# A change to a kernel

A Trainium2 kernel in raw Bass. Each change is traced through the code before it is run; then its result is given, and at the end why.

## The inputs

From the reference program:

~~~python
D_MODEL = 1024
BATCH = 1
SEQ = 512
DEPTH = 2
N_EVEN = (DEPTH + 1) // 2
N_ODD = DEPTH // 2
D_A = D_MODEL // 2
D_B = D_MODEL // 2
CONV_A = 31
CONV_B = 3
D_IN_EVEN = 2 * D_A + 3 * D_B
D_RNN = D_MODEL
RNN_BLOCK = 256
RNN_HEADS = D_RNN // RNN_BLOCK
CONV_C = 4
LRU_C = 8.0
N_EXPERTS = 16
N_EXPERT_GROUPS = 4
EXPERTS_PER_GROUP = N_EXPERTS // N_EXPERT_GROUPS
TOP_K = 2
D_EXPERT = D_MODEL
MOE_BLOCK = 128
LN_EPS = 1e-5
ALPHA = (2.0 * DEPTH) ** 0.25
BETA = (8.0 * DEPTH) ** -0.25
HEAD_DIM = 64
SWA_HEADS = 8
SWA_KV_HEADS = 2
SWA_WINDOW = 128
SWA_BLOCK = SWA_WINDOW
RWKV_HEADS = 8
RWKV_DIM = RWKV_HEADS * HEAD_DIM
RWKV_W_LORA = 64
RWKV_A_LORA = 64
RWKV_G_LORA = 128
RWKV_GN_EPS = 64e-5
NSA_HEADS = 16
NSA_KV_HEADS = 4
CMP_LEN = 32
CMP_STRIDE = 16
CMP_HIDDEN = 256
SEL_LEN = 64
N_SEL = 8
NSA_WINDOW = 256
NSA_QBLOCK = 64
N_BRANCH = 3
D_FF = 2816
CONV_WIDTH = 3
NORM_EPS = 1e-6
N_EVEN_2 = (DEPTH + 1) // 2
N_ODD_2 = DEPTH // 2
SWA_Q_COLS = SWA_HEADS * HEAD_DIM
def setup_inputs(seed=0):
    out = dict(first_inputs(seed))
    for name, value in second_inputs(seed + 1).items():
        if name != "x":
            out[name + "_2"] = value
    return out
def setup_inputs(seed=0):
    import zlib
    import numpy as np
    out = dict(_drawn_inputs(seed))
    spreads = {}
    factors = {'odd_b_gate_a': 7.403,
     'odd_b_gate_x': 7.023,
     'swa_sinks_2': 2.866,
     'rwkv_ln_b_2': 6.418,
     'nsa_cmp_pos_k_2': 8.0,
     'ffn_conv_b_2': 6.941}
    for name, (base, spread) in spreads.items():
        noise = np.random.default_rng([zlib.crc32(name.encode()), seed]).standard_normal(out[name].shape)
        drawn = base * np.exp(spread * noise) if base else spread * noise
        out[name] = __import__('jax').numpy.asarray(drawn.astype(out[name].dtype))
    for name, factor in factors.items():
        out[name] = (out[name] * factor).astype(out[name].dtype)
    return out
~~~

## The kernel

This version passes the check below. Parts that the changes do not touch are left out, as marked.

~~~python
import numpy as np
from contextlib import ExitStack
import concourse.bass as bass
# ... lines 4 to 9 stand in the diff
ALPHA = float((2.0 * 2) ** 0.25)
NB = 24
CDEC = -float(np.exp(-0.5))
NEG = -1e30
GUARD = -1e20
RING = 6
# ... lines 16 to 25 left out
    out, at = {}, 0
# ... lines 27 to 34 left out
def nsa_head(pos):
    t, half = pos // 2, pos % 2
    return (2 * (t // 4) + half) * 4 + t % 4
# ... lines 38 to 69 left out
        for half in range(2):
# ... lines 71 to 74 left out
        for half in range(2):
# ... lines 76 to 83 left out
def nsa_slope(h):
    return float(np.float32(2.0 ** (-(h + 1) / 2)))
# ... lines 86 to 99 left out
def chain(*streams):
    for g in streams:
        yield from g
class Lane:
# ... lines 104 to 106 left out
        self.items = []
        self.into = self.items
        self.seen = {}
    def now(self):
        return (self.sem, self.n)
    def wait(self, *toks):
        for sem, v in flat(toks):
            if v > self.seen.get(id(sem), 0):
                self.seen[id(sem)] = v
                self.into.append(("w", sem, v))
    def do(self, fn, *toks, inc=True):
        self.wait(*toks)
        if self.link and self.n:
            self.wait(self.now())
        if inc:
            self.n += 1
        self.into.append(("i", fn, (self.sem, 1) if inc else None))
        return self.now()
# ... lines 125 to 127 left out
        self.into = []
        self.items.append(("if", block, nblk, self.into))
    def end_if(self):
        self.into = self.items
    def play(self, e):
        def run(items, really):
            for it in items:
                if it[0] == "w":
                    e.wait_ge(it[1], it[2])
                elif it[0] == "i":
                    if really:
                        ins = it[1](e)
                        if it[2]:
                            ins.then_inc(*it[2])
                    elif it[2]:
                        (e.sem_inc(*it[2]) if it[2][1] == 16 else e.drain().then_inc(*it[2]))
# ... lines 144 to 149 left out
class Dmas:
    def __init__(self, lane, sems):
        self.lane, self.sems, self.i = lane, sems, 0
    def go(self, fn, *toks):
        k = len(self.sems)
        sem, prev = self.sems[self.i % k], 16 * (self.i // k)
        self.i += 1
        if prev:
            self.lane.wait((sem, prev))
        self.lane.wait(*toks)
        self.lane.into.append(("i", fn, (sem, 16)))
        return (sem, prev + 16)
    def copy(self, out, in_, *toks):
        return self.go(lambda e: e.dma_start(out, in_), *toks)
    def last(self):
        k = len(self.sems)
        return [(s, 16 * ((self.i - j + k - 1) // k)) for j, s in enumerate(self.sems) if self.i > j]
def build(nc, D, out, stop=99):
    ctx = ExitStack()
    with ctx:
        def sb(name, shape, dt=F32):
# ... lines 171 to 179 stand in the diff
        CS = sb("CS", [128, NCST])
        PR = sb("PR", [128, NPRM])
        SM = sb("SM", [128, 960])
        SI = sb("SI", [128, 64], I32)
        ps_t = [ctx.enter_context(nc.psum_tensor(f"P{i}", [128, 512], F32)) for i in range(8)]
        PS = [t[:, :] for t in ps_t]
        xd = [nc.dram_tensor(f"xd{i}", [512, 1024], F32).ap() for i in range(2)]
        yd = [nc.dram_tensor(f"yd{i}", [NB * 128, 1024], F32).ap() for i in range(2)]
        V = Lane(sem("s_v"), True)
        A = Lane(sem("s_a"), True)
        P = Lane(sem("s_p"), True)
        T = Lane(sem("s_t"), False)
        S = Lane(sem("s_s"), False)
        SD = Dmas(S, [sem(f"s_sd{i}") for i in range(24)])
        PD = Dmas(P, [sem(f"s_pd{i}") for i in range(16)])
        AD = Dmas(A, [sem(f"s_ad{i}") for i in range(8)])
        def cst(name):
            o, n = CO[name]
            return CS[:, o:o + n]
        def prm(name, i=None):
            o, n = PO[name]
            return PR[:, o:o + n] if i is None else PR[:, o + i:o + i + 1]
        def ar(off, *shape):
            n = int(np.prod(shape))
            v = AR[:, off:off + n]
            if len(shape) == 2:
                v = v.rearrange("p (a b) -> p a b", a=shape[0])
            if len(shape) == 3:
                v = v.rearrange("p (a b c) -> p a b c", a=shape[0], b=shape[1])
            return v
        class Small:
            at = 0
        def small(*shape):
            n = int(np.prod(shape))
            v = SM[:, Small.at:Small.at + n]
            Small.at += n
            assert Small.at <= 960
            if len(shape) == 2:
                v = v.rearrange("p (a b) -> p a b", a=shape[0])
            if len(shape) == 3:
                v = v.rearrange("p (a b c) -> p a b c", a=shape[0], b=shape[1])
            return v
        ident, ones = cst("ident"), cst("ones")
        def vts(o, a, s1, s2, op0, op1, *w):
            if op1 is None:
                return V.do(lambda e: e.tensor_scalar(o, a, s1, None, op0), *w)
            return V.do(lambda e: e.tensor_scalar(o, a, s1, s2, op0, op1), *w)
        def vtt(o, a, b, op, *w):
            return V.do(lambda e: e.tensor_tensor(o, a, b, op), *w)
        def vstt(o, a, s, b, op0, op1, *w):
            return V.do(lambda e: e.scalar_tensor_tensor(o, a, s, b, op0, op1), *w)
        def vcp(o, a, *w):
            return V.do(lambda e: e.tensor_copy(o, a), *w)
# ... lines 233 to 238 left out
        def act(o, a, f, *w, bias=None, scale=None, acc=None):
            kw = {}
            if bias is not None:
                kw["bias"] = bias
            if scale is not None:
                kw["scale"] = scale
            if acc is not None:
                kw["accum_out"] = acc
            return A.do(lambda e: e.activation(o, a, f, **kw), *w)
        def pe(o, pairs, *w, first=True, last=True):
            T.wait(*w)
            n = len(pairs)
            for i, (l, r) in enumerate(pairs):
                st, sp = first and i == 0, last and i == n - 1
                def mm(e, l=l, r=r, st=st, sp=sp):
                    return e.matmul(o, l, r, start=st, stop=sp, skip_group_check=True)
                T.do(mm, inc=(i == n - 1))
            return T.now()
        def tr(o, a, *w):
            k = a.shape[0]
            return T.do(lambda e: e.transpose(o, a, ident[0:k, 0:k]), *w)
        MUL, ADD, SUB, MAX = ALU.mult, ALU.add, ALU.subtract, ALU.max
        class Banks:
# ... lines 262 to 265 left out
            def __setitem__(self, b, toks):
                assert b not in self.idle
                self.readers[b] = toks
                self.idle.append(b)
        bfree = Banks()
# ... lines 271 to 279 stand in the diff
            s = take()
            toks = [SD.copy(dst(W[s]), sr, wfree[s]) for dst, sr in parts]
            return s, toks
        def chunk(w, c0, n=512, rows=slice(0, 1024)):
# ... lines 284 to 290 stand in the diff
        boot_t = list(boot)
        for lane in (V, A, P):
            lane.wait(boot)
        V.wait(x_tok)
        A.wait(x_tok)
        gb_free = [None]
        def gains(rows):
            w = [V.now(), T.now(), gb_free[0]]
            return [PD.copy(GB[:, i, 0:r.shape[-1]], r.partition_broadcast(128), w)
                    for i, r in enumerate(rows)]
        into = {"kind": None, "toks": []}
# ... lines 302 to 308 stand in the diff
            a = act(rstd2[:, t:t + 1], ss[:, t, 0:1], ACT.Sqrt, bias=cst("eps6"), scale=1.0 / 1024)
            vrec(rstd2[:, t:t + 1], rstd2[:, t:t + 1], a)
            vts(h, X[:, t, :], rstd2[:, t:t + 1], None, MUL, None)
        def xpose(t, toks):
# ... lines 313 to 319 stand in the diff
                T.wait(toks, bfree[b], boot_t)
# ... lines 321 to 334 stand in the diff
        def taken():
            toks, into["toks"] = into["toks"], []
            return toks
        def colproj(s, st, xt, j, n=128):
            b = bk()
            tk = pe(PS[b][0:n, :], [(W[s][:, k, j:j + n], XT[:, k, :]) for k in range(8)], st, xt, bfree[b])
            return b, tk
# ... lines 342 to 369 left out
        def finish():
            tk = SD.copy(out.rearrange("(t p) d -> p t d", p=128), X[:, :, :], V.now())
            for lane in (S,):
                lane.wait(tk, SD.last(), PD.last(), AD.last())
        def conv_mixer():
            apad, bb, pp = ar(0, 4, 542), ar(2168, 4, 512), ar(4216, 4, 514)
            O = ar(6272, 8, 512)
            gt = gains([D["ln1_g"][0:1, :], D["ln1_b"][0:1, :]])
# ... lines 378 to 387 stand in the diff
                        e = act(TMP[:, j, 0:512], PS[b], ACT.Sigmoid, tk)
                        vtt(apad[:, j, 30:542], apad[:, j, 30:542], TMP[:, j, 0:512], MUL, e)
                    elif c == 2:
                        e = act(bb[:, j, :], PS[b], ACT.Copy, tk)
                    elif c == 3:
                        e = act(pp[:, j, 2:514], PS[b], ACT.Copy, tk)
# ... lines 394 to 406 stand in the diff
            sq = []
            for j in range(4):
# ... lines 409 to 460 left out
        gate = small(2, 4)
# ... lines 462 to 465 left out
        def ranks(o, v, n, *w):
            g, q = ar(0, n, 4, 4), ar(256, n, 4, 4)
            hi = v.unsqueeze(2).broadcast_to([128, n, 4, 4])
            lo = v.unsqueeze(3).broadcast_to([128, n, 4, 4])
# ... lines 470 to 475 left out
        def moe(l):
            xw = [AD.copy(xd[l].rearrange("(t p) d -> p t d", p=128), X[:, :, :], V.now())]
            gt = gains([D["ln2_g"][l:l + 1, :], D["ln2_b"][l:l + 1, :]])
# ... lines 479 to 484 stand in the diff
                tk = pe(PS[b][:, t * 16:t * 16 + 16],
                        [(XT[:, k, t * 128:t * 128 + 128], wr[:, k, :]) for k in range(8)], xt, wt)
# ... lines 487 to 594 left out
                    def go(e, b=b, s=s, w=w, c0=c0):
                        ex = e.value_load(SI[0:1, 36 + b:37 + b], min_val=0, max_val=15)
                        v = w[bass.ds(ex, 1), :, c0:c0 + 512].rearrange("e (k p) n -> p (e k) n", p=128)
                        return e.dma_start(W[s][:, :, :], v)
# ... lines 599 to 657 left out
            A.wait(V.now())
            V.wait(A.now())
# ... lines 660 to 670 left out
                    gather(b + 2)
                hT_t[b], flip_h[b] = flip(b, hh, hh_t[b], hT, T.now())
# ... lines 673 to 678 stand in the diff
            gu = {}
            for t in range(4):
# ... lines 681 to 692 left out
        def rglru_mixer():
# ... lines 694 to 711 left out
            vts(u, z, 8.0, None, MUL, None)
# ... lines 713 to 722 stand in the diff
                        n = (c - 2) * 4 + j
# ... lines 724 to 726 left out
                        o = XH[:, n, :]
# ... lines 728 to 734 stand in the diff
            wg = [W[s][:, 4 * i:4 * i + 4, :].rearrange("p a (b n) -> p (a b) n", b=2) for i in range(2)]
            ot = []
            T.wait(V.now(), st)
            for n in range(8):
                h, q = n // 2, n % 2
                tks = []
# ... lines 741 to 762 left out
        def ttr(o, a, m, slope, acc, *w):
            return V.do(lambda e: e.tensor_tensor_reduce(o, a, m, slope, GUARD, ADD, MAX, acc), *w)
        def hybrid():
            xt = taken()
            O, qT, kT, vS = ar(0, 8, 512), ar(4096, 4, 512), ar(6144, 512), ar(6656, 4, 128)
            sm, PT = ar(7168, 8, 256), ar(9216, 2, 512)
            lo12, lo13 = ar(10240, 512), ar(10752, 512)
            gt = gains([D["mix_post_g_2"][0:1, :]])
# ... lines 771 to 793 stand in the diff
                        bfree[b] = [act(kT, PS[b], ACT.Copy, tk)]
                    else:
# ... lines 796 to 799 left out
                        d = (r8(0, 0)[:, m, :] if m < 4 else r8(0, 1)[:, m - 4, :] if m < 8 else
# ... lines 801 to 810 stand in the diff
                k0 = 128 * (i + 1) - kn
                mk = cst("swam")[:, 256 - kn:256]
                for t2 in range(2):
                    for half in range(2):
                        pr = slice(64 * half, 64 * half + 64)
# ... lines 816 to 821 left out
                        for q in range(2):
                            pos = 2 * (2 * t2 + q) + half
# ... lines 824 to 838 left out
                T.wait(bfree[bo])
# ... lines 840 to 869 left out
                yield
# ... lines 871 to 877 stand in the diff
            V.wait(free_s)
            A.wait(free_s)
# ... lines 880 to 949 left out
            V.wait(T.now(), A.now())
            A.wait(T.now(), V.now())
            vset(Sm, 0.0)
            vset(S0, 0.0)
            T.wait(V.now(), A.now())
# ... lines 955 to 1129 left out
        def conv_ffn(l):
            xt = taken()
            gt = gains([D["ffn_post_g_2"][l:l + 1, :]])
            h = ar(0, 22, 512)
            vset(TMP[:, :, 0:2], 0.0, A.now())
# ... lines 1135 to 1147 stand in the diff
                    bfree[bg] = [e]
                    q = f"fcw{l}"
                    vts(o, x[:, 0:512], prm(q, n * 3), prm(f"fcb{l}", n), MUL, ADD, e, gdone.get(n - 2))
# ... lines 1151 to 1159 stand in the diff
            for n in range(2):
                sl = [load([(lambda t, q=q: t[:, 0:min(8, 22 - 8 * q), :],
# ... lines 1162 to 1172 left out
                for s, _ in sl:
                    wfree[s] = [T.now()]
            xpose(3, done)
# ... lines 1176 to 1182 stand in the diff
            O, qT, ksT, kwT = ar(0, 8, 512), ar(4096, 8, 512), ar(8192, 2, 512), ar(9216, 2, 512)
            vs = ar(10240, 4, 256)
            gl = GB[:, 1, 0:192].rearrange("p (t n) -> p t n", t=4)
            kcm = GB[:, 1, 192:316].rearrange("p (g c) -> p g c", g=4)
            vcm = GB[:, 1, 316:572]
            w2 = GB[:, 1, 572:828].rearrange("p (a k n) -> p a k n", a=2, k=2)
            w2t = [PD.copy(w2[:, i, :, :], D[f"nsa_cmp_w2_{q}_2"].rearrange("(k p) n -> p k n", p=128), V.now(), A.now())
# ... lines 1190 to 1220 stand in the diff
            for i, q in enumerate("kv"):
                s, st = w1s[i]
                w1 = W[s][:, :, :].rearrange("p a (b n) -> p (a b) n", b=2)
                V.wait(T.now())
                A.wait(T.now())
                for f in range(2):
                    fs = slice(f * 128, f * 128 + 128)
                    b = bk()
                    T.wait(bfree[b], st, kvt)
# ... lines 1230 to 1244 left out
                else:
                    for g in range(4):
# ... lines 1247 to 1394 stand in the diff
            stop = start + 1
# ... lines 1396 to 1401 stand in the diff
        for i in range(start, min(stop, 8)):
            into["kind"] = kinds[i + 1]
# ... lines 1404 to 1407 left out
        def _(e):
            S.play(e)
        @block.gpsimd
        def _(e):
            P.play(e)
        @block.scalar
        def _(e):
# ... lines 1415 to 1432 left out
    parts = {
        "adw": taps(a["even_a_dw"][0]), "adb": col(a["even_a_dw_b"]), "alg": col(a["even_a_ln_g"]),
        "alb": col(a["even_a_ln_b"]), "bdw": taps(a["even_b_dw"][0]), "cdw": taps(a["odd_c_dw"][0]),
        "cdb": col(a["odd_c_dw_b"]), "bga": col(a["odd_b_gate_a"]), "bgx": col(a["odd_b_gate_x"]),
        "lam": col(a["odd_lam"]), "mu": col(a["rwkv_mu_2"]), "w0": col(a["rwkv_w0_2"]), "a0": col(a["rwkv_a0_2"]),
        "kk": col(a["rwkv_k_k_2"]), "ka": col(a["rwkv_k_a_2"]), "rk": col(a["rwkv_r_k_2"]),
# ... lines 1439 to 1471 left out
    D = {k: nc.dram_tensor(f"in_{k}", list(v.shape), mybir.dt.from_np(v.dtype), kind="ExternalInput").ap()
         for k, v in arrays.items()}
# ... lines 1474 to 1483 left out
~~~

## The check

Each version is built for the chip and then run in the instruction-level simulator with its race detector on. The run must end, and the outputs must be finite and agree with the reference within bounds. A version can fail by a data race, a semaphore race, a deadlock, NaN or inf, wrong values, a read of memory that it has not written, or a refusal by the build. The simulator fills memory that was never written with NaN and refuses most reads of bytes that still belong to an earlier tile.

## Change 1, to the kernel above

~~~diff
--- before.py
+++ after.py
@@ -4,6 +4,7 @@
 from concourse import mybir
 F32 = mybir.dt.float32
 I32 = mybir.dt.int32
+F32R = mybir.dt.float32r
 ALU = mybir.AluOpType
 ACT = mybir.ActivationFunctionType
 AX = mybir.AxisListType.X
@@ -171,9 +172,13 @@
             return ctx.enter_context(nc.sbuf_tensor(name, shape, dt))
         def sem(name):
             return ctx.enter_context(nc.semaphore(name))
+        def twice(name, shape):
+            with nc.sbuf_tensor(name, shape, F32) as plain:
+                pass
+            return plain, ctx.enter_context(nc.sbuf_tensor(name + "r", shape, F32R))
         X = sb("X", [128, 4, 1024])
-        XT = sb("XT", [128, 8, 512])
-        W = [sb(f"W{i}", [128, 8, 512]) for i in range(RING)]
+        XT, XTR = twice("XT", [128, 8, 512])
+        W, WR = zip(*[twice(f"W{i}", [128, 8, 512]) for i in range(RING)])
         AR = sb("AR", [128, 11520])
         GB = sb("GB", [128, 2, 1024])
         TMP = sb("TMP", [128, 4, 520])
@@ -271,9 +276,11 @@
         def bk():
             return bfree.idle.pop(0)
         wfree = [[] for _ in range(RING)]
-        wturn = [0]
+        wturn, nring = [0], [4]
+        def ring(n):
+            wturn[0], nring[0] = 0, n
         def take():
-            s = wturn[0] % RING
+            s = wturn[0] % nring[0]
             wturn[0] += 1
             return s
         def load(parts):
@@ -284,7 +291,55 @@
             v = w[rows, c0:c0 + n].rearrange("(k p) n -> p k n", p=128)
             kk = v.shape[1]
             return load([(lambda t: t[:, 0:kk, 0:n], v)])
-        xt_tok = [SD.copy(XT[:, :, :], D["xT"])]
+        XTR, XLR = XTR[:, :, :], WR[5][:, :, :]
+        xparts = [XTR, XLR]
+        HB, HBR = [[w[:, 4 * i:4 * i + 4, :].rearrange("p a (b n) -> p (a b) n", b=2) for i in range(2)]
+                   for w in (W[4], WR[4])]
+        def stream(chunks):
+            items = [(ld, o, n, i == 0, i == len(cols) - 1) for ld, cols in chunks for i, (o, n) in enumerate(cols)]
+            read = [wfree[4], wfree[4]]
+            made, cur = {}, [None]
+            def split(i):
+                if i >= len(items):
+                    return
+                ld, o, n, new, _ = items[i]
+                if new:
+                    cur[0] = ld()
+                s, st = cur[0]
+                raw, lo = W[s][:, :, o:o + n], WR[s][:, :, o:o + n]
+                hi = HBR[i % 2][:, :, 0:n]
+                a = act(hi, raw, ACT.Copy, st, read[i % 2])
+                v = vtt(lo, raw, HB[i % 2][:, :, 0:n], SUB, a)
+                made[i] = (s, hi, lo, v)
+            split(0)
+            for i in range(len(items)):
+                split(i + 1)
+                s, hi, lo, v = made.pop(i)
+                yield hi, lo, v
+                read[i % 2] = [T.now()]
+                if items[i][4]:
+                    wfree[s] = [T.now()]
+            wfree[4] = [T.now()]
+        def three(w, j, n=128, ts=None):
+            hi, lo, _ = w
+            xh, xl = xparts
+            out = []
+            for k in range(8):
+                wh, wl = hi[:, k, j:j + n], lo[:, k, j:j + n]
+                ts_ = slice(0, 512) if ts is None else ts
+                h, l = xh[:, k, ts_], xl[:, k, ts_]
+                out += [(wh, h), (wh, l), (wl, h)] if ts is None else [(h, wh), (h, wl), (l, wh)]
+            return out
+        def colproj3(w, xt, j):
+            b = bk()
+            return b, pe(PS[b], three(w, j), w[2], xt, bfree[b])
+        def cols(w, c0, n=512, widths=(256, 256)):
+            at, o = [], 0
+            for q in widths:
+                at.append((o, q))
+                o += q
+            return (lambda: chunk(w, c0, n)), at
+        xt_tok = [SD.copy(XT[:, 4 * i:4 * i + 4, :], D["xT"][:, 4 * i:4 * i + 4, :]) for i in range(2)]
         first = [chunk(D["even_w_in"], 0)]
         boot = [SD.copy(PR[:, :], D["prm"]), SD.copy(CS[:, :], D["cst"])]
         x_tok = [SD.copy(X[:, :, :], D["x"].rearrange("(t p) d -> p t d", p=128))]
@@ -302,7 +357,7 @@
         H = [GB[:, 1, :], TMP[:, :, :].rearrange("p a b -> p (a b)")[:, 1024:2048]]
         h_read = [None, None]
         def prepare(t):
-            if into["kind"] in (None, "plain"):
+            if into["kind"] in (None, "plain", "split"):
                 return
             h = H[t % 2]
             act(h, X[:, t, :], ACT.Square, V.now(), h_read[t % 2], acc=ss[:, t, 0:1])
@@ -313,7 +368,7 @@
             kind = into["kind"]
             if kind is None:
                 return
-            source = X[:, t, :] if kind == "plain" else H[t % 2]
+            source = X[:, t, :] if kind in ("plain", "split") else H[t % 2]
             ts = slice(t * 128, t * 128 + 128)
             for q in range(2):
                 b = bk()
@@ -321,14 +376,20 @@
                 for k in range(4):
                     kk = 4 * q + k
                     d = tr(PS[b][:, k * 128:k * 128 + 128], source[:, kk * 128:kk * 128 + 128])
+                ks, p4 = slice(4 * q, 4 * q + 4), PS[b].rearrange("p (k n) -> p k n", k=4)
                 if kind == "plain":
-                    o, p_ = XT[:, 4 * q:4 * q + 4, ts], PS[b].rearrange("p (k n) -> p k n", k=4)
-                    e = act(o, p_, ACT.Copy, d) if q == 0 else vcp(o, p_, d)
+                    o = XT[:, ks, ts]
+                    e = act(o, p4, ACT.Copy, d) if q == 0 else vcp(o, p4, d)
+                elif kind == "split":
+                    e = act(XTR[:, ks, ts], p4, ACT.Copy, d)
+                    e = vtt(XLR[:, ks, ts], p4, XT[:, ks, ts], SUB, e, wfree[5])
                 else:
                     for k in range(4):
                         kk = 4 * q + k
-                        o, p_, g = XT[:, kk, ts], PS[b][:, k * 128:k * 128 + 128], prm(kind, kk)
-                        e = act(o, p_, ACT.Copy, d, scale=g) if q == 0 else vts(o, p_, g, None, MUL, None, d)
+                        e = act(XTR[:, kk, ts], p4[:, k, :], ACT.Copy, d, scale=prm(kind, kk))
+                    for k in range(4):
+                        kk = 4 * q + k
+                        e = vstt(XLR[:, kk, ts], p4[:, k, :], prm(kind, kk), XT[:, kk, ts], MUL, SUB, e, wfree[5])
                 bfree[b] = [e]
                 into["toks"].append(e)
             h_read[t % 2] = d
@@ -378,10 +439,43 @@
             vset(apad[:, :, 0:30], 0.0)
             zt = vset(pp[:, :, 0:2], 0.0)
             A.wait(zt)
-            for c in range(5):
-                s, st = first[0] if c == 0 else chunk(D["even_w_in"], c * 512)
-                for j in range(4):
-                    b, tk = colproj(s, st, xt_tok, j * 128)
+            def vconv(j):
+                vts(O[:, j, :], apad[:, j, 0:512], prm("adw", j * 31), prm("adb", j), MUL, ADD)
+                for i in range(1, 31):
+                    vstt(O[:, j, :], apad[:, j, i:i + 512], prm("adw", j * 31 + i), O[:, j, :], MUL, ADD)
+                    if i % TAPS == 0:
+                        yield
+            tap = [ar(10368, 512), ar(10880, 512)]
+            tap_read = [None, None]
+            def pconv(j, e):
+                o = O[:, j, :]
+                a = act(o, apad[:, j, 0:512], ACT.Identity, e, scale=prm("adw", j * 31), bias=prm("adb", j))
+                for i in range(1, 31):
+                    u = i % 2
+                    a = act(tap[u], apad[:, j, i:i + 512], ACT.Copy, tap_read[u], scale=prm("adw", j * 31 + i))
+                    tap_read[u] = P.do(lambda e, u=u: e.tensor_tensor(o, o, tap[u], ADD), a)
+                    if i % PTAPS == 0:
+                        yield
+            TAPS, PTAPS = 6, 3
+            taps = []
+            xparts[:] = [XLR, XTR]
+            for k in range(8):
+                a = act(XLR[:, k, :], XT[:, k, :], ACT.Copy, xt_tok[k // 4])
+                e = vtt(XTR[:, k, :], XT[:, k, :], W[5][:, k, :], SUB, a)
+            xt = [e]
+            second = []
+            def one():
+                second.append(chunk(D["even_w_in"], 512))
+                return second[0]
+            ws = stream([((lambda: first[0]), [(0, 256)]), (one, [(0, 256)]), ((lambda: first[0]), [(256, 256)]),
+                         ((lambda: second[0]), [(256, 256)])] +
+                        [cols(D["even_w_in"], c * 512) for c in range(2, 5)])
+            order = [(0, (0, 1)), (1, (0, 1)), (0, (2, 3)), (1, (2, 3))] + [(c, (0, 1, 2, 3)) for c in (2, 3, 4)]
+            for c, js in order:
+                for j in js:
+                    if j % 2 == 0:
+                        w = next(ws)
+                    b, tk = colproj3(w, xt, (j % 2) * 128)
                     if c == 0:
                         e = act(apad[:, j, 30:542], PS[b], ACT.Copy, tk)
                     elif c == 1:
@@ -394,13 +488,19 @@
                     else:
                         e = vtt(pp[:, j, 2:514], pp[:, j, 2:514], PS[b], MUL, tk, A.now())
                     bfree[b] = [e]
-                wfree[s] = [T.now()]
-                if c == 1:
-                    for j in range(4):
-                        vts(O[:, j, :], apad[:, j, 0:512], prm("adw", j * 31), prm("adb", j), MUL, ADD)
-                        for i in range(1, 31):
-                            vstt(O[:, j, :], apad[:, j, i:i + 512], prm("adw", j * 31 + i), O[:, j, :], MUL, ADD)
-                    conv_done = V.now()
+                    if c == 1 and j == 1:
+                        taps += [pconv(0, V.now()), vconv(1)]
+                    if c == 1 and j == 3:
+                        taps[1] = chain(taps[1], vconv(2), vconv(3))
+                    for g in taps:
+                        next(g, None)
+            next(ws, None)
+            for g in taps:
+                for _ in g:
+                    pass
+            conv_done = [V.now(), P.now()]
+            wfree[5] = [T.now()]
+            xparts[:] = [XTR, XLR]
             T.wait(boot_t)
             b = bk()
             tk = pe(PS[b], [(cst("o512"), O[:, j, :]) for j in range(4)], conv_done, bfree[b])
@@ -479,6 +579,7 @@
             wr = ar(10240, 8, 16)
             wt = PD.copy(wr, D["w_router"].rearrange("(k p) n -> p k n", p=128), V.now(), T.now(), A.now())
             xt = taken()
+            ring(6)
             b = bk()
             T.wait(bfree[b])
             for t in range(4):
@@ -673,6 +774,7 @@
             down(NB - 1)
             for i in range(8):
                 bfree[i] = free[i]
+            ring(4)
             yg = [ar(1024 * i, 1024) for i in range(4)]
             spare = H[:]
             H[:] = [ar(4096, 1024), ar(5120, 1024)]
@@ -713,10 +815,12 @@
             sp_t = vts(z, z, -8.0, None, MUL, None)
             A.wait(sp_t)
             vset(TMP[:, :, 0:3], 0.0, A.now())
+            ws = stream([cols(D["odd_w_in"], c * 512) for c in range(4)])
             for c in range(4):
-                s, st = chunk(D["odd_w_in"], c * 512)
                 for j in range(4):
-                    b, tk = colproj(s, st, xt, j * 128)
+                    if j % 2 == 0:
+                        w = next(ws)
+                    b, tk = colproj3(w, xt, (j % 2) * 128)
                     if c < 2:
                         bfree[b] = [act(Y[:, c * 4 + j, :], PS[b], ACT.Gelu_apprx_tanh, tk, V.now())]
                     else:
@@ -728,7 +832,8 @@
                         vts(o, x[:, 0:512], prm("cdw", n * 4), prm("cdb", n), MUL, ADD, e)
                         for i in range(1, 4):
                             vstt(o, x[:, i:i + 512], prm("cdw", n * 4 + i), o, MUL, ADD)
-                wfree[s] = [T.now()]
+            next(ws, None)
+            wfree[5] = [T.now()]
             s, st = load([(lambda t, i=i: t[:, 4 * i:4 * i + 4, :].rearrange("p a (b n) -> p (a b) n", b=2),
                            D[w].rearrange("h (k p) n -> p (h k) n", p=128))
                           for i, w in enumerate(("odd_w_gate_a", "odd_w_gate_x"))])
@@ -771,23 +876,25 @@
             lt = [PD.copy(GB[:, 1, 0:512], D["w2a2"], V.now(), A.now()),
                   PD.copy(GB[:, 1, 512:1024], D["rwkv_g2_2"])]
             w2a2, g2 = GB[:, 1, 0:512], GB[:, 1, 512:1024]
-            ws = [chunk(D["hy_w_in_2"], c * 512) for c in range(5)]
-            sl = [take()]
+            ring(3)
+            ws = stream([cols(D["hy_w_in_2"], c * 512) for c in range(5)])
+            sl = [3, 2, 0, 1, 4, 5]
             vset(TMP[:, :, 0:1], 0.0, A.now())
             hold = {}
             def r8(i, half):
                 return W[sl[i]][:, 4 * half:4 * half + 4, :]
             for n in range(20):
-                s, st = ws[n // 4]
+                if n % 2 == 0:
+                    w = next(ws)
                 if n == 5:
                     b = bk()
                     T.wait(bfree[b])
                     for t in range(4):
                         tk = pe(PS[b][:, t * 128:t * 128 + 128],
-                                [(XT[:, k, t * 128:t * 128 + 128], W[s][:, k, 128:256]) for k in range(8)], st, xt)
+                                three(w, 128, 128, slice(t * 128, t * 128 + 128)), w[2], xt)
                     bfree[b] = [act(vS, PS[b].rearrange("p (t n) -> p t n", t=4), ACT.Copy, tk, T.now())]
                 else:
-                    b, tk = colproj(s, st, xt, (n % 4) * 128)
+                    b, tk = colproj3(w, xt, (n % 2) * 128)
                     if n < 4:
                         bfree[b] = [act(qT[:, n, :], PS[b], ACT.Copy, tk, scale=cst("qswa")[:, n:n + 1])]
                     elif n == 4:
@@ -801,10 +908,9 @@
                              r8(1, 0)[:, m - 8, :] if m < 12 else lo12 if m == 12 else lo13)
                         vtt(d, x[:, 0:512], x[:, 1:513], SUB, e, wfree[sl[0]], wfree[sl[1]] if m >= 8 else None)
                         zt = vstt(d, d, prm("mu", m), x[:, 1:513], MUL, ADD)
-                if n % 4 == 3:
-                    wfree[s] = [T.now()]
-                    if n // 4 in (0, 1, 2):
-                        sl.append(take())
+            next(ws, None)
+            wfree[5] = [T.now()]
+            ring(4)
             qk_t = [A.now()]
             def swa(i):
                 kn = 128 * min(i + 1, 2)
@@ -871,7 +977,6 @@
                 bfree[b] = [act(O[:, 0:4, i * 128:i * 128 + 128], PS[b].rearrange("p (t n) -> p t n", t=4),
                                 ACT.Copy, tk)]
             sm_read, pt_read, os_read = [None], [None, None], [None]
-            sl += [take(), take()]
             r, k, v, g = r8(0, 0), r8(0, 1), r8(1, 0), r8(1, 1)
             kap, bt, Vt, ms = r8(2, 0), r8(2, 1), r8(3, 0), r8(3, 1)
             free_s = [wfree[sl[q]] for q in (1, 2, 3, 4, 5)]
@@ -1135,13 +1240,16 @@
             V.wait(xt)
             w = D["ffn_w_up_2"][l]
             wv = w.rearrange("(k p) n -> p k n", p=128)
+            ws = stream([((lambda c=c: load([(lambda t, i=i: t[:, :, 256 * i:256 * i + 256],
+                                              wv[:, :, 2816 * i + 256 * c:2816 * i + 256 * c + 256])
+                                             for i in range(2)])), [(0, 256), (256, 256)]) for c in range(11)])
             for c in range(11):
-                s, st = load([(lambda t, i=i: t[:, :, 256 * i:256 * i + 256],
-                               wv[:, :, 2816 * i + 256 * c:2816 * i + 256 * c + 256]) for i in range(2)])
+                wg = next(ws)
+                gate = [colproj3(wg, xt, j * 128) for j in range(2)]
+                wv_ = next(ws)
                 for j in range(2):
                     n = 2 * c + j
-                    bg, tg = colproj(s, st, xt, j * 128)
-                    bv, tv = colproj(s, st, xt, 256 + j * 128)
+                    bg, tg = gate[j]
                     x = TMP[:, n % 2, 0:514]
                     o = TMP[:, 2 + n % 2, 0:512]
                     e = act(x[:, 2:514], PS[bg], ACT.Copy, tg, cdone.get(n - 2))
@@ -1151,9 +1259,11 @@
                     vstt(o, x[:, 1:513], prm(q, n * 3 + 1), o, MUL, ADD)
                     cdone[n] = vstt(o, x[:, 2:514], prm(q, n * 3 + 2), o, MUL, ADD)
                     gdone[n] = act(h[:, n, :], o, ACT.Gelu_apprx_tanh, cdone[n])
+                    bv, tv = colproj3(wv_, xt, j * 128)
                     e = vtt(h[:, n, :], h[:, n, :], PS[bv], MUL, gdone[n], tv)
                     bfree[bv] = [e]
-                wfree[s] = [T.now()]
+            next(ws, None)
+            wfree[5] = [T.now()]
             ht = [V.now()]
             wd = D["ffn_w_down_2"][l].rearrange("(k p) n -> p k n", p=128)
             bs, done = {}, None
@@ -1176,7 +1286,7 @@
             cdone.clear()
             gdone.clear()
         cdone, gdone = {}, {}
-        mx3, l3 = small(2, 3), small(2, 3)
+        mx3, l3 = small(3, 6), small(3, 6)
         def nsa():
             xt = taken()
             gt = gains([D["mix_post_g_2"][1:2, :]])
@@ -1190,31 +1300,30 @@
                    for i, q in enumerate("kv")]
             w = D["nsa_w_in_2"]
             V.wait(xt)
-            for c in range(2):
-                s, st = chunk(w, c * 512)
-                for j in range(4):
-                    b, tk = colproj(s, st, xt, j * 128)
-                    n = 4 * c + j
-                    bfree[b] = [act(qT[:, n, :], PS[b], ACT.Copy, tk, scale=cst("qnsa")[:, n:n + 1])]
-                wfree[s] = [T.now()]
-            s, st = chunk(w, 1024)
+            ws = stream([cols(w, 0), cols(w, 512), cols(w, 1024), cols(w, 1536),
+                         cols(w, 2560, 48, (48,)), cols(w, 2048)])
+            for n in range(8):
+                if n % 2 == 0:
+                    wp = next(ws)
+                b, tk = colproj3(wp, xt, (n % 2) * 128)
+                bfree[b] = [act(qT[:, n, :], PS[b], ACT.Copy, tk, scale=cst("qnsa")[:, n:n + 1])]
             w1s = [load([(lambda t: t[:, :, :].rearrange("p a (b n) -> p (a b) n", b=2),
                           D[f"nsa_cmp_w1_{q}_2"].rearrange("(k p) n -> p k n", p=128))]) for q in "kv"]
-            sa = take()
-            kv2 = [W[sa][:, 4 * i:4 * i + 4, :] for i in range(2)]
-            V.wait(wfree[sa])
-            A.wait(wfree[sa])
+            kv2 = [ar(2048 * q, 4, 512) for q in range(2)]
             for i in range(2):
-                for g in range(4):
-                    b = bk()
-                    T.wait(bfree[b], st, xt)
+                wp = next(ws)
+                for j in range(2):
+                    b, tk = colproj3(wp, xt, j * 128)
                     for half in range(2):
-                        tk = pe(PS[b][64 * half:64 * half + 64, :],
-                                [(W[s][:, k, 256 * i + 64 * g:256 * i + 64 * g + 64], XT[:, k, :]) for k in range(8)])
-                    e = act(kv2[i][0:64, g, :], PS[b][0:64, :], ACT.Copy, tk)
-                    e2 = vcp(kv2[i][64:128, g, 0:511], PS[b][64:128, 1:512], tk)
-                    bfree[b] = [e, e2]
-            wfree[s] = [T.now()]
+                        g, p_ = 2 * j + half, PS[b][64 * half:64 * half + 64, :]
+                        o0, o1, p1 = kv2[i][0:64, g, :], kv2[i][64:128, g, 0:511], p_[:, 1:512]
+                        if half == 0:
+                            act(o0, p_, ACT.Copy, tk)
+                            act(o1, p1, ACT.Copy)
+                        else:
+                            vcp(o0, p_, tk)
+                            vcp(o1, p1)
+                    bfree[b] = [A.now(), V.now()]
             kvt = [A.now(), V.now()]
             hid = TMP[:, :, :].rearrange("p a b -> p (a b)")[:, 0:248].rearrange("p (f n) -> p f n", f=2)
             pb_ = small(2)
@@ -1247,148 +1356,152 @@
                         tk = pe(PS[b][0:31, g * 64:g * 64 + 64],
                                 [(hid[:, f, g * 31:g * 31 + 31], w2[:, 1, f, :]) for f in range(2)])
                     bfree[b] = [act(vcm[0:31, :], PS[b][0:31, 0:256], ACT.Copy, tk)]
-            wfree[sa] = [T.now()]
-            s, st = chunk(w, 1536)
-            s_b = [None]
-            for j in range(2):
-                b, tk = colproj(s, st, xt, j * 128)
-                bfree[b] = [act(ksT[:, j, :], PS[b], ACT.Copy, tk)]
-            def vproj(o, s, st):
-                for t2 in range(2):
-                    b = bk()
-                    T.wait(bfree[b])
-                    for q in range(2):
-                        t = 2 * t2 + q
-                        tk = pe(PS[b][:, q * 256:q * 256 + 256],
-                                [(XT[:, k, t * 128:t * 128 + 128], W[s][:, k, 256:512]) for k in range(8)], st, xt)
-                    bfree[b] = [act(o[:, 2 * t2:2 * t2 + 2, :], PS[b].rearrange("p (a n) -> p a n", a=2), ACT.Copy, tk)]
-            vproj(vs, s, st)
-            wfree[s] = [T.now()]
-            s, st = chunk(w, 2048)
-            s4, st4 = chunk(w, 2560, 48)
-            sb_ = take()
-            A.wait(wfree[sb_])
-            V.wait(wfree[sb_])
+            def kproj(o):
+                wp = next(ws)
+                for j in range(2):
+                    b, tk = colproj3(wp, xt, j * 128)
+                    bfree[b] = [act(o[:, j, :], PS[b], ACT.Copy, tk)]
+            def vproj(o):
+                wp = next(ws)
+                bs = [bk(), bk()]
+                for t in range(4):
+                    o_ = PS[bs[t // 2]][:, t % 2 * 256:t % 2 * 256 + 256]
+                    tk = pe(o_, three(wp, 0, 256, slice(t * 128, t * 128 + 128)), wp[2], xt, bfree[bs[t // 2]])
+                for i in range(2):
+                    p_ = PS[bs[i]].rearrange("p (a n) -> p a n", a=2)
+                    bfree[bs[i]] = [act(o[:, 2 * i:2 * i + 2, :], p_, ACT.Copy, tk)]
+            kproj(ksT)
+            vproj(vs)
+            wp = next(ws)
+            b = bk()
+            T.wait(bfree[b])
+            for t in range(4):
+                tk = pe(PS[b][:, t * 48:t * 48 + 48], three(wp, 0, 48, slice(t * 128, t * 128 + 128)), wp[2])
+            bfree[b] = [act(gl, PS[b][:, 0:192].rearrange("p (t n) -> p t n", t=4), ACT.Sigmoid, tk)]
+            kproj(kwT)
+            sb_ = 5
             wf = W[sb_][:, :, :].rearrange("p a b -> p (a b)")
             vw = wf[:, 0:1024].rearrange("p (t n) -> p t n", t=4)
-            PT = [wf[:, 1024 + 1024 * i:2048 + 1024 * i] for i in range(2)]
-            oT = wf[:, 3072:4096]
-            for j in range(2):
-                b, tk = colproj(s, st, xt, j * 128)
-                bfree[b] = [act(kwT[:, j, :], PS[b], ACT.Copy, tk)]
-            vproj(vw, s, st)
-            wfree[s] = [T.now()]
-            b = bk()
-            T.wait(bfree[b], st4)
-            for t in range(4):
-                tk = pe(PS[b][:, t * 48:t * 48 + 48],
-                        [(XT[:, k, t * 128:t * 128 + 128], W[s4][:, k, 0:48]) for k in range(8)])
-            bfree[b] = [act(gl, PS[b][:, 0:192].rearrange("p (t n) -> p t n", t=4), ACT.Sigmoid, tk)]
-            wfree[s4] = [T.now()]
+            vproj(vw)
+            next(ws, None)
             tf = TMP[:, :, :].rearrange("p a b -> p (a b)")
             T.wait(A.now(), V.now())
             A.wait(T.now())
             br = (1, 2, 0)
-            sm_read, pt_read, ot_read = [None, None], [None, None], [None, None]
+            A.wait(wfree[4])
+            V.wait(wfree[4])
+            smb = W[4][:, :, :].rearrange("p a b -> p (a b)")
+            sms = [smb[:, 0:2048], smb[:, 2048:4096], wf[:, 1024:3072]]
+            xf = XT[:, :, :].rearrange("p a b -> p (a b)")
+            PT = [xf[:, 0:2048], xf[:, 2048:4096]]
+            sm_read, pt_read = [None] * 3, [None] * 2
             bo = [None]
-            def head(i, pos, u):
+            def pair(i, t, it):
+                u, u2 = it % 3, it % 2
                 nks, nkw = 128 * (i + 1), 128 * min(i + 1, 3)
                 w0 = 128 * (i + 1) - nkw
                 qi = slice(i * 128, i * 128 + 128)
-                t, half = pos // 2, pos % 2
-                hd = nsa_head(pos)
-                g = hd // 4
-                pr = slice(64 * half, 64 * half + 64)
-                sm = tf[:, 1024 * u:1024 * u + 1024]
+                h0 = nsa_head(2 * t)
+                gp = t // 4
+                pr = [slice(64 * half, 64 * half + 64) for half in range(2)]
+                sm = [sms[u][:, 1024 * half:1024 * half + 1024] for half in range(2)]
                 parts = [(0, nks, cst("slcm")[:, 512 - nks:512]),
                          (nks, nkw, cst("winm")[:, 384 - nkw:384]),
                          (nks + nkw, 31, cst("cmpm")[:, i * 31:i * 31 + 31])]
-                keys = [ksT[pr, g // 2, 0:nks], kwT[pr, g // 2, w0:w0 + nkw], kcm[pr, g, :]]
+                keys = [[ksT[r, gp, 0:nks], kwT[r, gp, w0:w0 + nkw], kcm[r, 2 * gp + half, :]]
+                        for half, r in enumerate(pr)]
                 m, l = mx3[:, u, :], l3[:, u, :]
-                bA, bB = bk(), bk()
-                outs = [PS[bA][:, 0:nks], PS[bB][:, 0:nkw], PS[bB][:, 384:415]]
-                tks = [pe(outs[q], [(qT[pr, t, qi], keys[q])], bfree[bA if q == 0 else bB]) for q in range(3)]
-                yield
-                ev = []
+                bs = [(bk(), bk()) for half in range(2)]
+                outs = [[PS[x][:, 0:nks], PS[y][:, 0:nkw], PS[y][:, 384:415]] for x, y in bs]
+                tks = []
+                T.wait(bfree[bs[0][0]], bfree[bs[0][1]], bfree[bs[1][0]], bfree[bs[1][1]])
                 for q in range(3):
-                    o_, n_, mk = parts[q]
-                    ev.append(ttr(sm[:, o_:o_ + n_], outs[q], mk, nsa_slope(hd), m[:, br[q]:br[q] + 1],
-                                  tks[0 if q == 0 else 2], sm_read[u]))
-                bfree[bA] = [ev[0]]
-                bfree[bB] = [ev[2]]
+                    for half in range(2):
+                        tk = pe(outs[half][q], [(qT[pr[half], t, qi], keys[half][q])])
+                    tks.append(tk)
+                yield
+                for half in range(2):
+                    for q in range(3):
+                        o_, n_, mk = parts[q]
+                        c = 3 * half + br[q]
+                        e = ttr(sm[half][:, o_:o_ + n_], outs[half][q], mk, nsa_slope(h0 + 4 * half), m[:, c:c + 1],
+                                tks[0 if q == 0 else 2], sm_read[u])
+                        if q == 0:
+                            bfree[bs[half][0]] = [e]
+                    bfree[bs[half][1]] = [e]
                 e = vts(m, m, -1.0, None, MUL, None)
-                for q in range(3):
-                    o_, n_, _ = parts[q]
-                    a = act(sm[:, o_:o_ + n_], sm[:, o_:o_ + n_], ACT.Exp, e, bias=m[:, br[q]:br[q] + 1],
-                            acc=l[:, br[q]:br[q] + 1])
+                for half in range(2):
+                    for q in range(3):
+                        o_, n_, _ = parts[q]
+                        c = 3 * half + br[q]
+                        x = sm[half][:, o_:o_ + n_]
+                        a = act(x, x, ACT.Exp, e, bias=m[:, c:c + 1], acc=l[:, c:c + 1])
+                yield
                 vts(l, l, 1e-30, None, MAX, None, a)
                 vrec(l, l)
-                vtt(l, l, gl[:, i, hd * 3:hd * 3 + 3], MUL)
-                for q in range(3):
-                    o_, n_, _ = parts[q]
-                    e = vts(sm[:, o_:o_ + n_], sm[:, o_:o_ + n_], l[:, br[q]:br[q] + 1], None, MUL, None)
+                l2 = l.rearrange("p (h c) -> p h c", h=2)
+                vtt(l2, l2, gl[:, i, :].rearrange("p (h c) -> p h c", c=3)[:, h0:h0 + 5:4, :], MUL)
+                for half in range(2):
+                    for q in range(3):
+                        o_, n_, _ = parts[q]
+                        c = 3 * half + br[q]
+                        x = sm[half][:, o_:o_ + n_]
+                        e = vts(x, x, l[:, c:c + 1], None, MUL, None)
                 yield
                 nt = (nks + nkw) // 128 + 1
-                pt = PT[u]
                 evs = []
                 T.wait(e)
-                for q in range(0, nt, 4):
-                    b = bk()
-                    T.wait(bfree[b])
-                    hi = min(q + 4, nt)
-                    for j in range(q, hi):
-                        n_ = 128 if j < nt - 1 else 31
-                        tk = tr(PS[b][0:n_, (j - q) * 128:(j - q) * 128 + 128], sm[:, j * 128:j * 128 + n_])
-                    full = hi if hi < nt else nt - 1
-                    if full > q:
-                        o, p_ = pt[:, q * 128:full * 128], PS[b][:, 0:(full - q) * 128]
-                        evs.append(act(o, p_, ACT.Copy, tk, pt_read[u]) if q == 0 else vcp(o, p_, tk, pt_read[u]))
-                    if hi == nt:
-                        j = nt - 1
-                        o = pt[0:31, j * 128:j * 128 + 128]
-                        p_ = PS[b][0:31, (j - q) * 128:(j - q) * 128 + 128]
-                        evs.append(act(o, p_, ACT.Copy, tk, pt_read[u]) if q == 0 else vcp(o, p_, tk, pt_read[u]))
-                    bfree[b] = [evs[-1]]
+                pt = [PT[u2][:, 1024 * half:1024 * half + 1024] for half in range(2)]
+                for half in range(2):
+                    for q in range(0, nt, 4):
+                        b = bk()
+                        T.wait(bfree[b])
+                        hi = min(q + 4, nt)
+                        for j in range(q, hi):
+                            n_ = 128 if j < nt - 1 else 31
+                            tk = tr(PS[b][0:n_, (j - q) * 128:(j - q) * 128 + 128], sm[half][:, j * 128:j * 128 + n_])
+                        full = hi if hi < nt else nt - 1
+                        if full > q:
+                            o, p_ = pt[half][:, q * 128:full * 128], PS[b][:, 0:(full - q) * 128]
+                            evs.append(act(o, p_, ACT.Copy, tk, pt_read[u2]))
+                        if hi == nt:
+                            j = nt - 1
+                            o = pt[half][0:31, j * 128:j * 128 + 128]
+                            p_ = PS[b][0:31, (j - q) * 128:(j - q) * 128 + 128]
+                            evs.append(act(o, p_, ACT.Copy, tk, pt_read[u2]))
+                        bfree[b] = [evs[-1]]
                 sm_read[u] = tk
                 yield
-                vals = [vs[:, j, g * 64:g * 64 + 64] for j in range(i + 1)] + \
-                       [vw[:, w0 // 128 + j, g * 64:g * 64 + 64] for j in range(nkw // 128)]
-                pairs = [(pt[:, j * 128:j * 128 + 128], vals[j]) for j in range(nt - 1)]
-                pairs.append((pt[0:31, (nt - 1) * 128:nt * 128], vcm[0:31, g * 64:g * 64 + 64]))
-                if pos % 8 == 0:
+                if t % 4 == 0:
                     bo[0] = bk()
                     T.wait(bfree[bo[0]])
-                ob = bo[0]
-                tk = pe(PS[ob][:, (pos % 8) * 64:(pos % 8) * 64 + 64], pairs, evs)
-                pt_read[u] = tk
-                if pos % 8 == 7:
-                    q = pos // 8
-                    e = act(oT[:, q * 512:q * 512 + 512], PS[ob], ACT.Copy, tk, ot_read[q])
-                    bfree[ob] = [e]
-                    yield
-                    b = bk()
-                    T.wait(bfree[b], e)
-                    for j in range(4):
-                        tk = tr(PS[b][:, j * 128:j * 128 + 128], oT[:, (4 * q + j) * 128:(4 * q + j) * 128 + 128])
-                    ot_read[q] = tk
-                    bfree[b] = [vcp(O[:, 4 * q:4 * q + 4, qi], PS[b].rearrange("p (t n) -> p t n", t=4), tk)]
-            hs = [head(it // 16, it % 16, it % 2) for it in range(64)]
-            def go(it):
-                if 0 <= it < 64:
-                    next(hs[it], None)
-            for it in range(64 + 3):
-                go(it)
-                go(it - 1)
-                go(it)
-                go(it - 2)
-                go(it - 3)
+                T.wait(evs)
+                for j in range(nt):
+                    for half in range(2):
+                        g = slice((2 * gp + half) * 64, (2 * gp + half) * 64 + 64)
+                        v_ = (vs[:, j, g] if j <= i else vw[:, w0 // 128 + j - i - 1, g] if j < nt - 1 else
+                              vcm[0:31, g])
+                        p_ = pt[half][0:128 if j < nt - 1 else 31, j * 128:j * 128 + 128]
+                        tk = pe(PS[bo[0]][pr[half], t % 4 * 128:t % 4 * 128 + 128], [(v_, p_)],
+                                first=j == 0, last=j == nt - 1)
+                pt_read[u2] = tk
+                if t % 4 == 3:
+                    q = t // 4
+                    bfree[bo[0]] = [act(O[:, 4 * q:4 * q + 4, qi], PS[bo[0]].rearrange("p (t n) -> p t n", t=4),
+                                        ACT.Copy, tk)]
+            hs = [pair(it // 8, it % 8, it) for it in range(32)]
+            for it in range(32 + 4):
+                for q in (1, 0, 3, 2, 4):
+                    if 0 <= it - q < 32:
+                        next(hs[it - q], None)
             gb_free[0] = A.now()
             wfree[sb_] = [T.now(), A.now()]
+            wfree[4] = [T.now()]
             V.wait(T.now())
             post(D["nsa_w_out_2"], O, [A.now(), V.now()], gt)
         stages = [conv_mixer, lambda: moe(0), rglru_mixer, lambda: moe(1), hybrid, lambda: conv_ffn(0), nsa,
                   lambda: conv_ffn(1)]
-        kinds = [None, "plain", "plain", "plain", "mpg0", "fpg0", "mpg1", "fpg1", None]
+        kinds = [None, "plain", "split", "plain", "mpg0", "fpg0", "mpg1", "fpg1", None]
         start = 0
         if stop < 0:
             start = -stop - 1
@@ -1396,6 +1509,8 @@
             into["kind"] = kinds[start]
             if start:
                 wfree[0] = first[0][1]
+            A.wait(xt_tok)
+            V.wait(xt_tok)
             for t in range(4):
                 prepare(t)
                 xpose(t, [V.now()] + x_tok)
~~~

### Trace

1. The hunks, in order.
- `F32R` dtype added.
- `twice()`: an F32 tensor is allocated and freed, then an F32R tensor of the same shape follows. This gives `XT/XTR` and `W[i]/WR[i]`.
- The ring size becomes variable: `nring` starts at 4, set by `ring(n)`.
- `stream`, `three`, `colproj3`, `cols`: weights are split into hi (`HBR`, in slot 4) and lo (in place, `WR[s]`); `XLR = WR[5]`; `xT` loads in two DMAs.
- `prepare`/`xpose`: new kind `"split"`; writes `XTR` and `XLR`.
- `conv_mixer`: `vconv`, `pconv` (ScalarE plus GpSimd), `tap` in `AR`, reordered stream.
- `moe`: `ring(6)`, then `ring(4)`.
- `rglru_mixer`, `conv_ffn`: use the stream, set `wfree[5]`.
- `hybrid`: `ring(3)`, `sl = [3, 2, 0, 1, 4, 5]`, three `take()` sites removed.
- `nsa`: `mx3,l3` grow to (3,6); `kv2` moves to `AR`; `sms` sit in `W[4]`/`W[5]`; `PT` in `XT`; `pair` replaces `head`.
- `kinds[2]` becomes `"split"`; extra waits for `stop < 0`.

2. Aliasing. `act(hi, ...)` writes `HBR` and `vtt(lo, raw, HB[...])` reads `HB`, so the scheme needs `plain` and its `r` twin at one address. Is a read of `HB` a read of bytes written under another name? Under that name nothing writes `HB` first, and the plain handle is used after its `with` exits. How the allocator and simulator treat this is not printed, and the Trainium skill does not say. The question stays open and is not decided here.

3. Operand legality. DMAs target `W[s]` and `XT`, both F32 from F32 sources, so no cast is issued from the sync queue. The Trainium skill ("DMA: Bandwidth & Descriptors") makes a float32r destination a cast, and none occurs. `P.do(tensor_tensor(o, o, tap[u]))` touches only `AR`, which is SBUF. `vtt(XLR, p4, XT, ...)` has one PSUM input. All legal.

4. Space. `tap[1]` ends at 10880+512 = 11392 ≤ 11520; `O` ends at 6272+4096 = 10368, where `tap[0]` starts. The twins add nothing if they alias. `Small` grows by 24; its total cannot be formed from the printed lines.

5. `conv_mixer` stream. The items use slots 0, 1, 0, 1, then 2, 2, 3, 3, 0, 0. Each of the first four is a last column and sets `wfree[s]`. The load of c=4 into slot 0 is issued in `split(8)`, when `wfree[0]` holds the `T.now()` taken after item 2. Those matmuls waited on the split's `v`, so the raw reads are finished too. `act(hi)` for item i+1 waits `read[(i+1)%2]`, set after item i−1's matmuls, which closes the reuse of the half-buffer.

6. `XLR`/`XTR` preparation. `act(XLR[k], XT[k])` waits `xt_tok[k//4]`; `vtt(XTR[k], ...)` waits `a`. `xt = [e]` is the last link of the V chain. With `xparts` swapped, hi is in `XLR` and lo in `XTR`, which is consistent.

7. `pconv(0)`. Its first `act` waits `V.now()`, taken after the gating `vtt` of j=1. The first GpSimd add waits on a later `act`; A is linked, so `o` is written. `tap[u]` reuse waits `tap_read[u]`. Twelve trips at 3 taps cover all 30 taps. `conv_done` carries V and P. No gap.

8. `hybrid`, `ring(3)`: chunks go to slots 0, 1, 2, 0, 1. `r8(0)` is `W[3]`, outside the ring. `r8(1)` is `W[2]`, first written at m ≥ 8, that is n ≥ 14. Chunk 2's last item is 5; `wfree[2]` is updated at the `next(ws)` of n = 12, before the wait `wfree[sl[1]]`. Later `free_s` covers slots 2, 0, 1, 4, 5 with tokens set by the `next(ws)` calls, the final `next(ws, None)` and `wfree[5]`. The release of these slots at the end of `hybrid` is left out.

9. `nsa` ring after `conv_ffn(0)`: 11 + 6 takes from 0 leave 17, so chunks 0, 1, 2 take slots 1, 2, 3. Chunk 2 loads in `split(4)`, before `w1s`, which take slots 0 and 1. `wfree[1]` is fresh from chunk 0. Chunk 3 takes slot 2, chunk 4 slot 3. Chunk 5 loads during the gate `next(ws)` into slot 0, the `w1s[0]` slot; its release inside the `kv` loop is left out.

10. `kv2` copies. One `colproj3` fills all 128 partitions of bank b. ScalarE reads partitions 0–63 and VectorE reads 64–127, both after `tk`. The Trainium skill ("PSUM — Partial Sum Buffer") states that two engines on different quadrants of one bank run clean, so no collision arises. `bfree[b]` holds both lanes. `kv2` now lies at `AR[0:4096]`, the `O` region. The removed `V.wait(wfree[sa])` guarded a W slot. V's writes follow `tk`, which follows the previous stage's matmuls in program order. `O` is first written after `T.wait`/`A.wait(T.now())`.

11. `vproj(vw)` writes `W[5][0:1024]`, which is `XLR`. Both `act` calls wait the final `tk`, after all four t groups have read `XLR`. Each bank holds two groups run one after the other; the second `start` clears bits only after the first group has finished.

12. `sms[2]` and `PT`. `ttr` into `sms` waits `tks`, later on T than every `XLR`/`HBR` read; `V.wait(wfree[4])` is also present. `PT` in `XT` is written by A after `A.wait(T.now())`. Width: i=3 gives 512+384+31 = 927 ≤ 1024, and nt = 8.

13. `pair` schedule. Stage k of a pair runs at trip it+k, in order q = 1, 0, 3, 2, 4. Stage 1 of pair p+3 (trip p+4) waits `sm_read[u]`, set by pair p's stage 3 at trip p+3. That token follows `T.wait(e)`, so `m` and `l` reuse is ordered as well. Stage 3 of p+2 (trip p+5) waits `pt_read`, set at trip p+4. The `Exp` waits `e`, and the normalising `vts` waits `a`.

14. Banks. Stage 1 of the previous pair returns its four banks before stage 0 takes four, `bo` holds one, and stage 3 returns each bank at once. At most six of eight are out, so `pop(0)` finds one. Stage 3's bank is read by A alone.

15. The P·V groups. The two halves interleave in one bank on partitions 0–63 and 64–127. By the PSUM page, `first_mm` clears only the quadrants written, so the halves are independent. Successive t use disjoint columns after the earlier group ends. The score matmuls from row tiles 0 and 64 go to different banks `bs[0]`, `bs[1]`. Head indices: `nsa_head(2t+1) = h0+4`, and `h0:h0+5:4` picks both; the largest is 11+4 = 15. The output layout puts half on partitions 64·half of chunk t, as the old transpose did.

16. Exit of `nsa`. `post`'s `xpose` rewrites `XTR` and `XLR`; `XLR` waits `wfree[5] = [T.now(), A.now()]`, and `XTR` writes follow later transposes on T. In `moe`, `ring(6)` loads into slots 4 and 5 wait the `wfree` tokens set after the stream. Whether `moe(0)` leaves slot 5 idle before the `"split"` writes depends on lines left out.

17. Weighing. No printed line shows a certain fault. The riskiest new access is the `act` into `vw` over `XLR`, closed by the wait on the last `tk`. The open risks are the twin-name aliasing of step 2 and the unseen releases of steps 8, 9 and 16. The forecast is a pass, with moderate confidence.

Verdict before the run: it passes the check (chance of passing: 57 in 100).

### Result

The version read memory that it had not written, or went out of bounds.

~~~text
RuntimeError: Attempt to read data for sbuf tensor W5 (id: 19) accessed memory that's potentially conflicting with
  - W5r (line 178, 
~~~

## Trying a fix

The message says that a read under `W5` met bytes held by `W5r`; it is cut after "line 178,". Step 2 left this question open. In `conv_mixer`, `act(XLR[:, k, :], ...)` writes through `WR[5]`, and the next line, added by the change, reads the rounded value back as `W[5][:, k, :]`. That is the first printed read of `W5`, and nothing has written it under that name. Three more reads cross names: `HB` after `hi`, and `XT` after `XTR` in both new branches of `xpose`. A repair has to read each rounded value under the name that wrote it. Mending the readers keeps the aliasing for DMA loads into the plain names, which later plain reads meet before the twin overwrites them.

~~~diff
--- before.py
+++ after.py
@@ -310,5 +310,5 @@
                 hi = HBR[i % 2][:, :, 0:n]
                 a = act(hi, raw, ACT.Copy, st, read[i % 2])
-                v = vtt(lo, raw, HB[i % 2][:, :, 0:n], SUB, a)
+                v = vtt(lo, raw, hi, SUB, a)
                 made[i] = (s, hi, lo, v)
             split(0)
@@ -383,5 +383,5 @@
                 elif kind == "split":
                     e = act(XTR[:, ks, ts], p4, ACT.Copy, d)
-                    e = vtt(XLR[:, ks, ts], p4, XT[:, ks, ts], SUB, e, wfree[5])
+                    e = vtt(XLR[:, ks, ts], p4, XTR[:, ks, ts], SUB, e, wfree[5])
                 else:
                     for k in range(4):
@@ -390,5 +390,5 @@
                     for k in range(4):
                         kk = 4 * q + k
-                        e = vstt(XLR[:, kk, ts], p4[:, k, :], prm(kind, kk), XT[:, kk, ts], MUL, SUB, e, wfree[5])
+                        e = vstt(XLR[:, kk, ts], p4[:, k, :], prm(kind, kk), XTR[:, kk, ts], MUL, SUB, e, wfree[5])
                 bfree[b] = [e]
                 into["toks"].append(e)
@@ -462,5 +462,5 @@
             for k in range(8):
                 a = act(XLR[:, k, :], XT[:, k, :], ACT.Copy, xt_tok[k // 4])
-                e = vtt(XTR[:, k, :], XT[:, k, :], W[5][:, k, :], SUB, a)
+                e = vtt(XTR[:, k, :], XT[:, k, :], XLR[:, k, :], SUB, a)
             xt = [e]
             second = []
~~~

Each subtraction now reads the rounded half under the name that wrote it, at the same address and with the same waits, so the order of events and the space totals stay as they were. The new risk is that the build or the simulator refuses a float32r input beside a float32 one on VectorE. The first fault stopped the run early, so a left-out read across names, a race or a wrong value may still follow. A pass is somewhat likelier than not. Chance of passing: 66 in 100.

The patched version passed the check.

The run confirms that the reads under the twin names are accepted, float32r inputs on VectorE included; it was not made on a chip. It tests the four hunks together, so the need for the `HB` and `XT` ones is not proven singly. Addresses, waits and instruction order are as before, so the patch quiets the ownership check while the program does the same work. It gives up no overlap; `HB` stays defined but unused.

## Why change 1 failed

The deciding rule is the check's refusal of a read whose bytes belong to another tile. The message shows that it also holds against the later tensor `W5r`: its write took the bytes, and the read came under the freed name `W5`. Before the change each buffer had one name, so no read could meet bytes written under another name. `twice()` took that protection away.

The failing read already waits on `a`, so with twins at one address a chip would likely read the bytes just written (not run).

The trace in hindsight. Step 2 found the pattern on `HB` ("Under that name nothing writes `HB` first") and then set it aside: "The question stays open and is not decided here." The check's description already says that most reads of bytes that still belong to an earlier tile are refused, and `twice()` shows two tensors, the plain one freed. That pointed to a refused read.

Step 6 stood on the failing line but wrote it as "`vtt(XTR[k], ...)` waits `a`". It dropped the operand `W[5][:, k, :]` and for that read checked only ordering. Step 17's "No printed line shows a certain fault" is therefore false: this line was printed. The patched version reads that operand as `XLR[:, k, :]` and passes.

Step 7's "Twelve trips" is wrong: `pconv(0)` gets 1 + 4 + 12 = 17 trips and has 10 yields, which is harmless. Step 9 counted takes "from 0", but any loads in `hybrid` after `ring(4)` are left out, so its slot numbers are unproved.

To carry over. Where a change lays two tensors over the same SBUF bytes, whatever their dtypes, list for every read which name last wrote those bytes. This simulator refuses most reads under the other name even when a semaphore orders them.
